# A change to a kernel

A Trainium2 kernel in Tile. Each change is traced through the code before it is run; then its result is given, and at the end why.

## The inputs

From the reference program:

~~~python
D_MODEL = 1024
BATCH = 1
SEQ = 1024
DEPTH = 2
D_MIX = D_MODEL
A_WIDTH = D_MIX // 2
A_GROUPS = 8
A_GDIM = A_WIDTH // A_GROUPS
CHUNK = 128
B_HEADS = 8
HEAD_DIM = (D_MIX - A_WIDTH) // B_HEADS
B_WIDTH = B_HEADS * HEAD_DIM
IDX_HEADS = 8
IDX_DIM = HEAD_DIM
TOPK_MAX = 256
Q_BLOCK = 128
ROPE_THETA = 10000.0
LN_EPS = 1e-5
ALPHA = (2.0 * DEPTH) ** 0.25
BETA = (8.0 * DEPTH) ** -0.25
SPLITS = (A_WIDTH, A_WIDTH, A_WIDTH, B_WIDTH, HEAD_DIM, HEAD_DIM, B_WIDTH,
          IDX_HEADS * IDX_DIM, IDX_DIM, IDX_HEADS)
D_IN = sum(SPLITS)
SPLIT_POINTS = tuple(int(p) for p in np.cumsum(SPLITS)[:-1])
DEPTH_2 = 1
N_HEADS = 8
N_KV_HEADS = 2
HEAD_DIM_2 = 64
GQA_GROUP = N_HEADS // N_KV_HEADS
ATTN_DIM = N_HEADS * HEAD_DIM_2
KV_DIM = N_KV_HEADS * HEAD_DIM_2
WINDOW = 128
ATTN_BLOCK = 128
ROT_DIM = HEAD_DIM_2 // 4
ROPE_THETA_2 = 500000.0
CONV_DIM = D_MODEL // 2
CONV_WIDTH = 3
PROJ_WIDTH = sum(SPLIT_SIZES)
N_GROUPS = 4
EXPERTS_PER_GROUP = 8
TOP_K = 2
def setup_inputs(seed=0):
    out = dict(first_inputs(seed))
    for name, value in second_inputs(seed + 1).items():
        if name != "x":
            out[name + "_2"] = value
    return out
def setup_inputs(seed=0):
    import zlib
    import numpy as np
    out = dict(_drawn_inputs(seed))
    spreads = {}
    factors = {'v_norm_g': 4.411,
     'v_norm_b': 4.388,
     'b_spatial': 3.148,
     'q_norm_g_2': 8.0,
     'k_norm_g_2': 8.0,
     'attn_sink_2': 8.0,
     'conv_b_2': 3.174,
     'b_router_group_2': 2.817,
     'b_router_expert_2': 6.383}
    for name, (base, spread) in spreads.items():
        noise = np.random.default_rng([zlib.crc32(name.encode()), seed]).standard_normal(out[name].shape)
        drawn = base * np.exp(spread * noise) if base else spread * noise
        out[name] = __import__('jax').numpy.asarray(drawn.astype(out[name].dtype))
    for name, factor in factors.items():
        out[name] = (out[name] * factor).astype(out[name].dtype)
    return out
~~~

## The kernel

This version passes the check below. Parts that the changes do not touch are left out, as marked.

~~~python
import math
from contextlib import ExitStack
import numpy as np
import concourse.bass as bass
import concourse.tile as tile
from concourse import mybir
from concourse._compat import with_exitstack
FT = mybir.dt.float32
FR = mybir.dt.float32r
BF = mybir.dt.bfloat16
I32 = mybir.dt.int32
I16 = mybir.dt.int16
U32 = mybir.dt.uint32
U16 = mybir.dt.uint16
F16 = mybir.dt.float16
AF = mybir.ActivationFunctionType
OP = mybir.AluOpType
AX = mybir.AxisListType
DVE = mybir.EngineType.DVE
SP = mybir.EngineType.SP
S = 1024
D = 1024
NT = 8
ALPHA = (2.0 * 2) ** 0.25
BIG = 1e30
SL = 96
NE = 32
# ... lines 28 to 32 left out
def tile_hybrid(ctx, tc, I, out):
    nc = tc.nc
    V, A, G, T = nc.vector, nc.scalar, nc.gpsimd, nc.tensor
    const = ctx.enter_context(tc.tile_pool(name="const", bufs=1))
    keep = ctx.enter_context(tc.tile_pool(name="keep", bufs=1))
    stage = ctx.enter_context(tc.tile_pool(name="stage", bufs=2))
    small = ctx.enter_context(tc.tile_pool(name="small", bufs=3))
    banks = {}
    psum2 = ctx.enter_context(tc.tile_pool(name="psum2", bufs=2, space=PSUM))
    def bank_plan(big, half, sm, tr, sc=0):
# ... lines 43 to 60 left out
    mhalf = const.tile([128, 16], FT, name="mhalf")
    V.memset(mhalf, -0.5)
    X = keep.tile([128, NT, 2, 512], FT, name="X")
# ... lines 64 to 83 left out
    def split(hi, lo, src, which="pool", sub=None):
# ... lines 85 to 90 left out
        return (sub or V).tensor_tensor(lo, src, hi.bitcast(FT), op=OP.subtract)
# ... lines 92 to 100 left out
    def wstage_(loads, k0, mul):
# ... lines 102 to 107 left out
        for src, w in loads:
# ... lines 109 to 114 left out
        hi = stage.tile([128, 2, 256], FR, name="whi", bufs=2)
        lo = stage.tile([128, 2, 256], FR, name="wlo", bufs=2)
# ... lines 117 to 143 left out
    def step(q):
# ... lines 145 to 150 left out
        ns, cost = ns if isinstance(ns, tuple) else (ns, 0.0)
# ... lines 152 to 186 left out
    def dense_nat(n, KT, lhs, tiles, evac, bgt=1300.0):
        nb = (len(tiles) + 3) // 4
        ps = [bank([128, 4, 256], "big") for _ in range(nb)]
        for k0 in range(0, KT, 2):
            hi, lo = wnext()
# ... lines 192 to 202 left out
    def dense_T(KT, rhs, evac, bgt=1300.0):
        ps = [bank([128, 1024], "big") for _ in range(2)]
        for k0 in range(0, KT, 2):
            hi, lo = wnext()
            for f in range(2):
                for kk in range(2):
                    k = k0 + kk
                    for h in range(2):
                        c = slice(h * 512, (h + 1) * 512)
                        mm3(ps[f][:, c], hi[:, kk, f * 128:(f + 1) * 128], lo[:, kk, f * 128:(f + 1) * 128],
# ... lines 213 to 217 left out
    def dense_T1(KT, rhs, evac, bgt=1300.0):
        ps = [None, None]
        for k0 in range(0, KT, 4):
            hi, lo = wnext()
            hi, lo = (x.rearrange("p a b -> p (a b)").rearrange("p (k c) -> p k c", c=128) for x in (hi, lo))
            for h in range(2):
                c = slice(h * 512, (h + 1) * 512)
                if k0 == 0:
                    ps[h] = bank([128, 512], "half")
                for kk in range(4):
                    k = k0 + kk
                    mm3(ps[h], hi[:, kk], lo[:, kk], rhs(k, 0)[:, c], rhs(k, 1)[:, c], start=(k == 0),
# ... lines 230 to 233 left out
    def load_row(dst, src, n):
        nc.sync.dma_start(dst, rows_of(src, n))
    def rms_tile(x, dst, g, scr):
        ss = small.tile([128, 1], FT, name="ss", bufs=8)
        A.activation(scr, x, AF.Square, accum_out=ss)
        ms = small.tile([128, 1], FT, name="ms", bufs=8)
        V.tensor_scalar(ms, ss, 1.0 / D, None, op0=OP.mult)
# ... lines 241 to 264 left out
    small1 = b1.enter_context(tc.tile_pool(name="small1", bufs=3))
    rows = b1.enter_context(tc.tile_pool(name="rows", bufs=1))
    big = b1.enter_context(tc.tile_pool(name="big1", bufs=2))
    att = b1.enter_context(tc.tile_pool(name="att", bufs=1))
    tmp = b1.enter_context(tc.tile_pool(name="tmp", bufs=2))
    xs = [dram.tile([S, D], FT, name=f"xs{i}") for i in range(2)]
    cosT = rows.tile([128, NT, 32], FT, name="cosT")
    sinT = rows.tile([128, NT, 32], FT, name="sinT")
    def rope_tables(after):
        posi = small1.tile([128, NT], I32, name="posi", bufs=1)
        d = nc.sync.dma_start(posi, bass.AP(tensor=I["positions"].tensor, offset=I["positions"].offset,
                                        ap=[[1, 128], [128, NT]]), allow_slow_non_contiguous=True)
        follow(d, after.ins.name, "not beside the first modulation rows")
        posf = small1.tile([128, NT], FT, name="posf", bufs=1)
        V.tensor_copy(posf, posi)
        invf = small1.tile([128, 32], FT, name="invf", bufs=1)
        load_row(invf, I["c_invf"], 32)
        w_ = [tmp.tile([128, NT, 64], FT, name="ang", tag="s2") for _ in range(2)]
        ang, kk, r = w_[0][:, :, 0:32], w_[1][:, :, 0:32], w_[1][:, :, 32:64]
# ... lines 284 to 287 left out
        for which, q in ((sinT, 0.0), (cosT, 0.25)):
            V.tensor_scalar(kk, ang, 1.0 / (2 * math.pi), q, op0=OP.mult, op1=OP.add)
            V.tensor_scalar(kk, kk, MAGIC, None, op0=OP.add)
            V.tensor_scalar(kk, kk, MAGIC, None, op0=OP.subtract)
# ... lines 292 to 297 left out
    cb = rows.tile([128, NT], FT, name="cb")
    def silu_c(c8):
        cc = bank([128, NT], "sm")
        T.transpose(cc, c8, ident[0:NT, 0:NT])
        th = small1.tile([128, NT], FT, name="cct", bufs=1)
        A.activation(th, cc, AF.Tanh, scale=0.5)
        V.scalar_tensor_tensor(th, th, 1.0, cc, op0=OP.add, op1=OP.mult)
        V.tensor_scalar(cb, th, 0.5, None, op0=OP.mult)
    def row4(name):
        return tmp.tile([128, D], FT, name=name, tag="w4", bufs=4)
    FP = ((1, 1), (1, 1), (1, 1), (1, 1))
# ... lines 309 to 315 stand in the diff
        cols = tmp.tile([128, 2, 2, 8], FT, name="cols", tag="s2")
        bcol, mcol = cols[:, 0], cols[:, 1]
        V.tensor_copy(bcol.rearrange("p a c -> p (a c)"), pb)
        V.tensor_scalar(bcol[:, 1, :], bcol[:, 1, :], 1.0, None, op0=OP.add)
        def products(c, n, e):
            accs = {}
            w_ = 128 * n
# ... lines 323 to 329 stand in the diff
                    raw = tmp.tile([128, kn, w_], FT, name="adaw", **FB[fb[0] % len(FB)])
                    fb[0] += 1
                    nc.sync.dma_start(raw, I["w_ada"][0, k0 * 128:(k0 + kn) * 128, c0:c0 + w_]
                                      .rearrange("(k p) c -> p k c", p=128))
                    for kk in range(kn):
                        k = k0 + kk
                        r, m = raw[:, kk, :], cb[:, k:k + 1]
                        if e[part] == "m":
                            T.matmul(pr, m, r, start=k == 0, stop=k == 7)
                        elif k == 0:
                            V.tensor_scalar(acc, r, m, None, op0=OP.mult)
                        else:
                            V.scalar_tensor_tensor(acc, r, m, acc, op0=OP.mult, op1=OP.add)
                if e[part] == "m":
                    A.activation(acc[0:1], pr, AF.Copy)
            return c, n, e, accs
        def use(c, n, e, accs):
            pm = bank([128, 2, n], "sm")
            for part in (1, 0):
                for cc in range(n):
                    np_ = 1 if e[part] == "m" else 128
                    T.matmul(pm[:, part, cc:cc + 1], accs[part][0:np_, cc * 128:(cc + 1) * 128], onesf[0:np_],
                             start=(part, cc) == (1, 0), stop=True, skip_group_check=True)
            r = V.tensor_tensor(mcol[:, :, c:c + n], pm, bcol[:, :, c:c + n], op=OP.add)
            for cc in range(c, c + n):
                for b in range(2):
                    ps = bank([128, 4, 128], "tr")
                    for j in range(4):
# ... lines 358 to 364 stand in the diff
                        A.activation(y, pv, AF.Identity, scale=mcol[:, 1, cc:cc + 1], bias=mcol[:, 0, cc:cc + 1])
                    else:
                        V.tensor_scalar(y, pv, mcol[:, 1, cc:cc + 1], mcol[:, 0, cc:cc + 1], op0=OP.mult, op1=OP.add)
                    (G if FP[cc // 2][b] else V).tensor_tensor(hT[1][:, cc, ts], y, hT[0][:, cc, ts].bitcast(FT), op=OP.subtract)
            return r
        last = None
        for grp in GRP:
            accs = products(*grp)
            if last:
                use(*last)
            last = accs
        return use(*last)
    FY = ((0, 1), (0, 1), (0, 1), (0, 0))
    GRP = ((0, 2, "vv"), (2, 2, "vv"), (4, 2, "vv"), (6, 2, "vv"))
    modd = dram.tile([6, D], FT, name="modd")
    ADA, SG1, SG2, SG3 = 650.0, 1400.0, 700.0, 700.0
# ... lines 381 to 389 stand in the diff
                                      .rearrange("(k p) c -> p k c", p=128))
                follow(d, after.ins.name, "not beside the first products")
                for kk in range(2):
                    if k + kk == 0:
                        V.tensor_scalar(acc, raw[:, 0, :], cb[:, 0:1], None, op0=OP.mult)
                    else:
                        V.scalar_tensor_tensor(acc, raw[:, kk, :], cb[:, k + kk:k + kk + 1], acc, op0=OP.mult, op1=OP.add)
                    yield ADA, ADC
            yield 1500.0
            ps = bank([128, 512], "sm")
            T.matmul(ps[0:1], onesf, acc, start=True, stop=True)
            yield 1500.0
            V.scalar_tensor_tensor(bt, ps[0:1], add, bt, op0=OP.add, op1=OP.add)
            if part == 2:
                V.tensor_scalar(bt, bt, 0.5 / ALPHA, None, op0=OP.mult)
            r = 3 * l + part
            nc.sync.dma_start(modd[r:r + 1, h * 512:(h + 1) * 512], bt)
            yield 100.0
    def mod_row(dst, l, part):
        load_row(dst, modd[3 * l + part], D)
    def run(g):
        for _ in g:
            pass
    def norm(dst, x, eps=1e-5):
        mv = stats(x, D)
        rs = small1.tile([128, 1], FT, name="rs", bufs=8)
        rsqrt(rs, mv[:, 1:2], eps, 1)
        nb = small1.tile([128, 1], FT, name="nb", bufs=8)
        V.scalar_tensor_tensor(nb, mv[:, 0:1], -1.0, rs, op0=OP.mult, op1=OP.mult)
        A.activation(dst, x, AF.Identity, scale=rs[:, 0:1], bias=nb[:, 0:1])
# ... lines 420 to 424 left out
        e.tensor_tensor(y, y, add, op=OP.add)
    def to_T(src, t, hi, lo, n, half=None):
        for b in range(n // 4) if half is None else (half,):
            ps = bank([128, 4, 128], "tr")
            for j in range(4):
                T.transpose(ps[:, j, :], src[:, (b * 4 + j) * 128:(b * 4 + j + 1) * 128], ident)
            d = (slice(None), slice(b * 4, b * 4 + 4), slice(t * 128, (t + 1) * 128))
            A.activation(hi[d], ps, AF.Copy)
            V.tensor_tensor(lo[d], ps, hi[d].bitcast(FT), op=OP.subtract)
    def rope(dst, src, t, H, eng):
        if t is None:
# ... lines 436 to 441 left out
        eng.tensor_tensor(tb[:, :, a], src[:, :, b], sw, op=OP.mult)
        eng.tensor_tensor(tb[:, :, b], src[:, :, a], sw, op=OP.mult)
        for c in (a, b):
            eng.tensor_tensor(dst[:, :, c], src[:, :, c], cw, op=OP.mult)
        eng.tensor_tensor(dst[:, :, a], dst[:, :, a], tb[:, :, a], op=OP.subtract)
        eng.tensor_tensor(dst[:, :, b], dst[:, :, b], tb[:, :, b], op=OP.add)
    def stack_T(hh, ll, src):
        for b in range(2):
            ps = bank([128, 4, 128], "tr")
            for j in range(4):
                T.transpose(ps[:, j, :], src[:, b * 4 + j, :, :].rearrange("p a d -> p (a d)"), ident)
# ... lines 453 to 455 left out
            V.tensor_tensor(ll[:, d], pv, hh[:, d].bitcast(FT), op=OP.subtract)
    def heads_T(src, pool, bufs):
        ps = bank([128, 4, 128], "tr")
        for j in range(4):
            T.transpose(ps[:, j, :], src[:, j * 128:(j + 1) * 128], ident)
        r = []
        for g in range(2):
            q = pool.tile([128, 4, 128], FR, name=f"qT{g}", tag="qT", bufs=bufs)
            hi, lo = slice(64 * g, 64 * g + 64), slice(64 - 64 * g, 128 - 64 * g)
            A.activation(q[hi], ps[hi], AF.Copy)
            V.tensor_tensor(q[lo], ps[hi], q[hi].bitcast(FT), op=OP.subtract)
# ... lines 467 to 470 left out
    cbias = att.tile([128, 256], BF, name="cbias")
    def causal_bias():
        z = tmp.tile([128, 256], FT, name="s2")
        G.memset(z, 0.0)
        G.affine_select(cbias, z, pattern=[[-1, 256]], compare_op=OP.is_ge, fill=-BIG, base=128,
                        channel_multiplier=1)
    def layer(l, xin, hT=None):
        if hT is None:
            hT = [big.tile([128, 8, S], FR, name="s32") for _ in range(2)]
# ... lines 480 to 482 left out
        sfp = X[:, :, 1, 0:224]
# ... lines 484 to 489 left out
        kst = [att.tile([128, S], FR, name=f"kst{i}") for i in range(2)]
        kist = [tmp.tile([128, S], FR, name=f"kist{i}", tag="k4", bufs=2) for i in range(2)]
        for c0, c1, st in ((152, 352, kist), (0, 224, kst)):
            kr = X[:, :, 1, c1:c1 + 128].rearrange("p t (a d) -> p t a d", a=2)
# ... lines 494 to 496 left out
        vst = att.tile([128, NT, 128], FR, name="vst")
        A.activation(vst[:, :, 0:64], sfp[:, :, 64:128], AF.Copy)
        V.tensor_tensor(vst[:, :, 64:128], sfp[:, :, 64:128], vst[:, :, 0:64].bitcast(FT), op=OP.subtract)
        widx = att.tile([128, NT, 8], FT, name="widx")
        V.tensor_scalar(widx, sfp[:, :, 216:224], 8 ** -0.5, None, op0=OP.mult)
        Z = att.tile([128, 6, 512], FT, name="Z")
        def ev_qi(c):
            def f(t, ps):
                A.activation(Z[:, t - 2:t, c * 256:(c + 1) * 256], ps, AF.Copy)
# ... lines 506 to 517 stand in the diff
        def select(i):
            z = i % 2
            n = 128 * (i + 1)
            npart, w_ = parts(n)
            qf = Z[:, i - 2, :]
            qv = qf.rearrange("p (h d) -> p h d", d=64)
            rope(qv, qv, i, 8, G)
            yield 0.0, True, 4500.0, 0.0
            sc = tmp.tile([128, n], FT, name="s4")
            qT = heads_T(qf, tmp, 4)
            headed.add(i)
            yield 1200.0, True, 0.0, 0.0
            for g in range(2):
                for j in range(4):
                    h = 2 * j + g
                    for p in range(npart):
                        ps = bank([128, 512], "sm")
# ... lines 535 to 541 stand in the diff
                            V.tensor_scalar(d, rel[:, :w_], widx[:, i, h:h + 1], None, op0=OP.mult)
                        else:
# ... lines 544 to 601 stand in the diff
            thr = small1.tile([128, 1], I32, name=f"thr{z}", bufs=1)
            V.tensor_scalar(thr, cand, 65536.0, None, op0=OP.mult)
            V.tensor_tensor(thr, thr, ci, op=OP.bitwise_or)
            thr = thr.bitcast(FT)
            cnt = small1.tile([128, 1], FT, name=f"cnt{z}")
# ... lines 607 to 624 stand in the diff
            T.matmul(pf[0:1, a:b], ones, fl[:, a:b], start=True, stop=True)
            f1 = small1.tile([1, 1], FT, name="f1", bufs=1)
            V.tensor_reduce(f1, pf[0:1, a:b], axis=AX.X, op=OP.add)
            fi = small1.tile([1, 1], I32, name="fi", bufs=1)
            V.tensor_scalar(fi, f1, 0.5, None, op0=OP.is_ge)
# ... lines 630 to 655 stand in the diff
        now[0] = dve[0] = 0.0
        streams.extend([stream(x), 0.0, False] for x in ((2, 4, 6), (3, 5, 7)))
        def ev_c(sl, c, scale=1.0):
            def f(t, ps):
                A.activation(X[:, t:t + 2, sl, c * 256:(c + 1) * 256], ps, AF.Copy, scale=scale)
            return f
        for c in range(2):
            dense_nat(256, 8, lhs, range(NT), ev_c(0, c))
        def sgu():
# ... lines 665 to 667 left out
            wmh = tmp.tile([128, 8, 128], FR, name="wmh", tag="w4", bufs=4)
            wml = tmp.tile([128, 8, 128], FR, name="wml", tag="w4", bufs=4)
            ws = tmp.tile([128, 8, 128], FT, name="ws", tag="w4", bufs=4)
            nc.sync.dma_start(ws, I["w_spatial"][l].rearrange("g t s -> t g s"))
            G.affine_select(ws, ws, pattern=[[0, 8], [-1, 128]], compare_op=OP.is_ge, fill=0.0, base=0,
                            channel_multiplier=1)
            bs = small1.tile([128, 8], FT, name="bs", bufs=1)
            nc.sync.dma_start(bs, I["b_spatial"][l].rearrange("g t -> t g"), allow_slow_non_contiguous=True)
            mvs = small1.tile([128, NT, 2], FT, name="mvs", bufs=1)
            for t in range(NT):
                st = small1.tile([128, 6], FT, name="bst1")
                V.bn_stats(st, X[:, t, 0, :])
                V.bn_aggr(mvs[:, t, :], st)
                yield 700.0, 650.0
            rsv = small1.tile([128, NT], FT, name="rsv", bufs=1)
            rsqrt(rsv, mvs[:, :, 1], 1e-5, NT)
            nbv = small1.tile([128, NT], FT, name="nbv", bufs=1)
            V.scalar_tensor_tensor(nbv, mvs[:, :, 0], -1.0, rsv, op0=OP.mult, op1=OP.mult)
            for t in range(NT):
                xv = X[:, t, 0, :]
                A.activation(xv, xv, AF.Identity, scale=rsv[:, t:t + 1], bias=nbv[:, t:t + 1])
                G.tensor_tensor(xv, xv, vg[:, 0, :], op=OP.mult)
                G.tensor_tensor(xv, xv, vg[:, 1, :], op=OP.add)
                yield SG1
            to_T(ws.rearrange("p g s -> p (g s)"), 0, wmh, wml, 8)
            yield 1300.0, 1200.0
            vss = {}
            for g in range(9):
                if g < 8:
                    vs = vss[g] = tmp.tile([128, 2, NT, 64], FR, name="vs", tag="w4", bufs=4)
                    split(vs[:, 0], vs[:, 1], X[:, :, 0, g * 64:(g + 1) * 64], "act", G)
                    yield SG2
# ... lines 700 to 705 left out
                xu = X[:, :, 1, g * 64:(g + 1) * 64]
                V.scalar_tensor_tensor(xu, ps, bs[:, g:g + 1], xu, op0=OP.add, op1=OP.mult)
                yield SG3, 660.0
# ... lines 709 to 714 left out
        def heads(t):
            qTs[t] = heads_T(X[:, t, 0, :], tmp, 4)
        free, taken = [], {}
        def front(u):
            t, g, pr = units[u]
            n = 128 * (t + 1)
            npart, w_ = parts(n)
            if (g, pr) == (0, 0):
                heads(t)
            bia = cbias[:, 128:256] if t == 0 else (cbias if t == 1 else bias[t])
# ... lines 725 to 727 left out
            else:
                P = taken[u] = [free.pop(0) for _ in range(2)]
            Ps[u] = P
            sm = small1.tile([128, 2], FT, name="psum_")
            for hh in range(2):
                j = 2 * pr + hh
                mx = small1.tile([128, 2], FT, name="mx")
                for p in range(npart):
                    c = slice(p * w_, (p + 1) * w_)
                    ps = bank([128, 512], "sc" if banks["sc"] else "sm")
                    for a in range(2):
                        T.matmul(ps[:, :w_], qTs[t][g][:, j, :], kst[a][:, c], start=a == 0, stop=a == 1)
                    V.tensor_tensor_reduce(P[hh][:, c], ps[:, :w_], bia[:, c], -0.125, mx[:, 0:1] if p else 3e38,
                                           OP.add, OP.min, mx[:, p:p + 1])
                Pv = P[hh][:, :n]
                A.activation(Pv, Pv, AF.Exp, bias=mx[:, npart - 1:npart], scale=-1.0, accum_out=sm[:, hh:hh + 1])
            rc = small1.tile([128, 2], FT, name="rc")
# ... lines 745 to 747 left out
        def back(u):
# ... lines 749 to 753 left out
            for j0 in range(0, t + 1, 2):
# ... lines 755 to 762 left out
                else:
                    pt2 = tmp.tile([128, 2, 2, 256], FR, name="pt2", tag="w4", bufs=4)
# ... lines 765 to 767 left out
                V.tensor_tensor(ptl[:, :jn], pv[:, :jn], pth[:, :jn].bitcast(FT), op=OP.subtract)
# ... lines 769 to 774 left out
            if pr == 1:
                yb = X[:, t, 0, :].rearrange("p (f c) -> p f c", f=4)
# ... lines 777 to 782 left out
        def attend():
            while done[0] < len(units):
                u = done[0]
                while fronts[0] < len(units):
# ... lines 787 to 792 left out
                    yield 200.0 + 1000.0 * (t + 1) / 4, 200.0 + 270.0 * (t + 1)
                if fronts[0] > u:
                    back(u)
                    done[0] += 1
                    yield 200.0 + 1000.0 * (t + 1) / 4, 200.0 + 270.0 * (t + 1)
                else:
                    yield 700.0
        for c in range(2):
            dense_nat(256, 8, lhs, range(NT), ev_c(0, c))
        def ropes():
            for t in range(NT):
                qv = X[:, t, 0, :].rearrange("p (h d) -> p h d", d=64)
                rope(qv, qv, t, 8, G)
                yield 3000.0
# ... lines 807 to 809 left out
        def ev_za(c):
            def f(t, ps):
                xa = X[:, t:t + 2, 1, c * 256:(c + 1) * 256]
# ... lines 813 to 818 left out
        ztd = dram.tile([128, 4, S], FT, name=f"ztd{l}")
        def ev_zb(f):
            def f_(h, ps):
                th = tmp.tile([128, 512], FT, name="s2")
                with tc.high_priority(offset=ZP):
                    A.activation(th, ps, AF.Tanh, scale=0.5)
# ... lines 825 to 832 left out
        for f in range(4):
            dense_T1(8, lambda k, a: hT[a][:, k, :], ev_zb(f), ZBB)
            if f == RA:
                bg_until(lambda: {4, 5} <= set(bias))
# ... lines 837 to 841 left out
        gate = [stage.tile([128, 512], FT, name="gate", tag="whi", bufs=2) for _ in range(2)]
        for h in range(2):
            load_row(gate[h], modd[3 * l + 2, h * 512:(h + 1) * 512], 512)
        wo = [big.tile([128, 2, 4, S], FR, name="s32") for _ in range(2)]
        def load_wo():
            for h in range(2):
                hs = slice(h * 512, (h + 1) * 512)
                for k in range(8):
                    raw = stage.tile([128, 512], FT, name="wraw", bufs=3)
                    nc.sync.dma_start(raw, I["w_out"][l, k * 128:(k + 1) * 128, hs])
                    w_ = wo[k // 4]
                    split(w_[:, 0, k % 4, hs], w_[:, 1, k % 4, hs], raw, "act", V if k % 4 in WOV else G)
                    yield WOY
        bg_until(lambda: {6, 7} <= scored)
        ln = [tmp.tile([128, 2, 512], FT, name="ln", tag="k4", bufs=2) for _ in range(2)]
# ... lines 857 to 860 left out
            load_row(shift, I["norm1_g_2"][0], D)
        else:
            scale1 = row4("scale1")
            mod_row(shift, 1, 0)
            mod_row(scale1, 1, 1)
        bg_until(lambda: 7 in bias)
# ... lines 867 to 878 stand in the diff
            late[:] = [LATE, d.ins.name]
            ps = bank([128, 4, 128], "tr")
            for j in range(4):
                T.transpose(ps[:, j, :], X[:, t, 1, j * 128:(j + 1) * 128], ident)
            ya = split_T(ps, "ya")
            yb = X[:, t, 0, :].rearrange("p (f c) -> p f c", f=4)
            V.tensor_tensor(yb, yb, zt, op=OP.mult)
            return ya, split_T(yb, "yb"), rt
        def fin2(t, ya, yb, rt):
            z = rt
            for h in range(2):
                hs = slice(h * 512, (h + 1) * 512)
                py = bank([128, 512], "half")
                for i, (hi, lo) in enumerate((ya, yb)):
                    for k in range(4):
                        mm3(py, hi[:, k, :], lo[:, k, :], wo[i][:, 0, k, hs], wo[i][:, 1, k, hs],
# ... lines 895 to 912 left out
        for _ in range(WOE):
            next(wo_, None)
        pend, halfway, seen = list(range(done[0] // 4)), [], done[0]
        while True:
            with tc.high_priority(offset=HATT):
                if next(att_, None) is None:
# ... lines 919 to 937 left out
            fin2(t, *fin1(t))
        bank_plan(2, 0, 2, 2)
        return xout
    ones = const.tile([128, 1], BF, name="ones")
    V.memset(ones, 1.0)
    onesf = const.tile([128, 1], FT, name="onesf")
# ... lines 944 to 952 stand in the diff
    silu_c(c8)
    causal_bias()
    for t in range(NT):
        norm(Xf[:, t, :], Xf[:, t, :])
    hT0 = [big.tile([128, 8, S], FR, name="s32") for _ in range(2)]
    rope_tables(first_h(hT0))
# ... lines 959 to 961 left out
    keep2 = ctx.enter_context(tc.tile_pool(name="keep2", bufs=1))
# ... lines 963 to 965 left out
    tmp2 = b2.enter_context(tc.tile_pool(name="tmp2", bufs=2))
    small2 = b2.enter_context(tc.tile_pool(name="small2", bufs=3))
    hT = [big2.tile([128, 8, S], FR, name="s32") for _ in range(2)]
# ... lines 969 to 973 left out
    attnf = f16.tile([128, 4, S], FT, name="attnf", tag="f16")
    convf = f16.tile([128, 4, S], FT, name="convf", tag="f16")
# ... lines 976 to 979 left out
    def ev_q2(dst, c0):
        def f(t, ps):
            A.activation(X[:, t:t + 2, dst, c0:c0 + 256], ps, AF.Copy)
# ... lines 983 to 993 left out
    wbias = att2.tile([128, 384], BF, name="wbias")
    wz = tmp2.tile([128, 384], FT, name="s2")
    G.memset(wz, 0.0)
    G.affine_select(wz[:, 0:128], wz[:, 0:128], pattern=[[1, 128]], compare_op=OP.is_ge, fill=-BIG, base=0,
                    channel_multiplier=-1)
    G.affine_select(wz[:, 256:384], wz[:, 256:384], pattern=[[-1, 128]], compare_op=OP.is_ge, fill=-BIG, base=0,
                    channel_multiplier=1)
    V.tensor_copy(wbias, wz)
    kst2 = [[att2.tile([128, S], FR, name=f"kst2_{j}{a}") for a in range(2)] for j in range(2)]
    vst2 = [att2.tile([128, NT, 128], FR, name=f"vst2_{j}") for j in range(2)]
# ... lines 1004 to 1008 left out
    def kv_prep():
        for j in range(2):
            vv = X[:, :, 1, 128 + 64 * j:192 + 64 * j]
            A.activation(vst2[j][:, :, 0:64], vv, AF.Copy)
            V.tensor_tensor(vst2[j][:, :, 64:128], vv, vst2[j][:, :, 0:64].bitcast(FT), op=OP.subtract)
        k = X[:, :, 1, 0:128].rearrange("p t (h d) -> p t h d", d=64)
        sq = X[:, :, 1, 256:384].rearrange("p t (h d) -> p t h d", d=64)
        G.tensor_tensor(sq, k, k, op=OP.mult)
        yield 3000.0
        ss = small2.tile([128, NT, 2], FT, name="kss", bufs=1)
        V.tensor_reduce(ss, sq, axis=AX.X, op=OP.add)
        V.tensor_scalar(ss, ss, 1.0 / 64, None, op0=OP.mult)
        rs = small2.tile([128, NT, 2], FT, name="krs", bufs=1)
        rsqrt(rs.rearrange("p t h -> p (t h)"), ss.rearrange("p t h -> p (t h)"), 1e-6, 16)
        yield 2000.0
        V.tensor_tensor(k, k, rs[:, :, :, None].to_broadcast([128, NT, 2, 64]), op=OP.mult)
        G.tensor_tensor(k, k, kg2[:, None, None, :].to_broadcast([128, NT, 2, 64]), op=OP.mult)
        yield 3000.0
# ... lines 1027 to 1029 left out
        yield 2000.0
        for j in range(2):
            kd = X[:, :, 1, 256 + 128 * j:384 + 128 * j].rearrange("p t (r d) -> p t r d", r=2)
            A.activation(kd[:, :, 0, :], k[:, :, j, :], AF.Copy)
            A.activation(kd[:, :, 1, :], k[:, :, j, :], AF.Copy)
            yield 1000.0
            stack_T(kst2[j][0], kst2[j][1], kd)
            yield 1500.0
    def q_prep(t):
        q = X[:, t, 0, :].rearrange("p (h d) -> p h d", d=64)
        ss = small2.tile([128, 8], FT, name="qss")
        sq = tmp2.tile([128, 8, 64], FT, name="s2")
        G.tensor_tensor(sq, q, q, op=OP.mult)
        V.tensor_reduce(ss, sq, axis=AX.X, op=OP.add)
        V.tensor_scalar(ss, ss, 1.0 / 64, None, op0=OP.mult)
        rs = small2.tile([128, 8], FT, name="qrs")
        rsqrt(rs, ss, 1e-6, 8)
# ... lines 1047 to 1081 left out
        V.tensor_tensor(sm, sm, mx, op=OP.add)
# ... lines 1083 to 1185 left out
    for br, src in enumerate((convf, attnf)):
# ... lines 1187 to 1226 left out
    G.iota(iot32, pattern=[[1, 32]], base=0, channel_multiplier=0, allow_small_or_imprecise_dtypes=True)
    rev = keep2.tile([128, 8], FT, name="rev")
    G.iota(rev, pattern=[[-1, 8]], base=8, channel_multiplier=0, allow_small_or_imprecise_dtypes=True)
    pcol1 = keep2.tile([128, 1], FT, name="pcol1")
    G.iota(pcol1, pattern=[[0, 1]], base=1, channel_multiplier=1, allow_small_or_imprecise_dtypes=True)
    kbase = keep2.tile([128, NT, 2], FT, name="kbase")
    G.iota(kbase, pattern=[[128, NT], [0, 2]], base=0, channel_multiplier=0, allow_small_or_imprecise_dtypes=True)
    iot128 = keep2.tile([128, 128], BF, name="iot128")
    G.iota(iot128, pattern=[[1, 128]], base=0, channel_multiplier=0, allow_small_or_imprecise_dtypes=True)
    lim = keep2.tile([128, NLIM], FT, name="lim")
    G.iota(lim, pattern=[[SL, NLIM]], base=SL, channel_multiplier=0, allow_small_or_imprecise_dtypes=True)
# ... lines 1238 to 1240 left out
    G.affine_select(tri, onesm, pattern=[[1, 128]], compare_op=OP.is_ge, fill=0.0, base=-1, channel_multiplier=-1)
    OHc = keep2.tile([128, 2, 32], BF, name="OHc")
    V.memset(OHc, 0.0)
    pos = keep2.tile([128, NT, 2], FT, name="pos")
# ... lines 1245 to 1254 left out
    def route(t, lg):
# ... lines 1256 to 1259 left out
        V.tensor_reduce(gm, gl, axis=AX.X, op=OP.max)
# ... lines 1261 to 1264 left out
        V.tensor_reduce(rg, og, axis=AX.X, op=OP.max)
# ... lines 1266 to 1300 left out
        ed, den, gt = f("ed", [2]), f("den", [2]), f("gt", [2, 2])
        A.activation(ed, m[:, :, 1], AF.Exp)
        V.tensor_reduce(pg, eg, axis=AX.X, op=OP.add)
        V.scalar_tensor_tensor(den, ed, 1.0, pg, op0=OP.add, op1=OP.mult)
# ... lines 1305 to 1345 left out
    for t in range(NT):
# ... lines 1347 to 1358 left out
        for _ in range(PRE[t]):
# ... lines 1360 to 1370 left out
        pl = bank([128, 64], "sm")
# ... lines 1372 to 1380 left out
    cnt = keep2.tile([128, NE], FT, name="cnt")
# ... lines 1382 to 1385 left out
    mo = ctx.enter_context(tc.tile_pool(name="moe", bufs=1))
    rt = ctx.enter_context(tc.tile_pool(name="route", bufs=1))
    listed = []
    def lists(pl=None):
        if pl is None:
            pl = bank([128, 512], "sm")
# ... lines 1392 to 1407 left out
        return G.indirect_dma_start(out=XG[b][0:SL], out_offset=None, in_=h2d,
                             in_offset=bass.IndirectOffsetOnAxis(ap=tcol, axis=0), bounds_check=S - 1, oob_is_err=False)
    def split_e(raw):
        w_ = mo.tile([128, 2, 8 * 256], FR, name="ew", bufs=3)
# ... lines 1412 to 1448 left out
        py = bank([SL, 2, 512], "big")
# ... lines 1450 to 1457 left out
        return G.indirect_dma_start(out=out, out_offset=bass.IndirectOffsetOnAxis(ap=ycol, axis=0), in_=yt,
                                    in_offset=None, bounds_check=S - 1, oob_is_err=False, compute_op=OP.add)
# ... lines 1460 to 1498 left out
        G.iota(iov, pattern=[[1, NOV]], base=0, channel_multiplier=0, allow_small_or_imprecise_dtypes=True)
        V.tensor_tensor(ovx, bc(cum[:, None, :], [128, NOV, NE]), bc(iov[:, :, None], [128, NOV, NE]), op=OP.is_le)
        V.tensor_reduce(ex, ovx, axis=AX.X, op=OP.add)
        V.tensor_tensor(ovx, ovx, bc(nbk[:, None, :], [128, NOV, NE]), op=OP.mult)
        V.tensor_reduce(sh, ovx, axis=AX.X, op=OP.add)
        V.tensor_tensor(sh, sh, iov, op=OP.subtract)
# ... lines 1505 to 1558 left out
~~~

## The check

Each version is built for the chip and then run in the instruction-level simulator with its race detector on. The run must end, and the outputs must be finite and agree with the reference within bounds. A version can fail by a data race, a semaphore race, a deadlock, NaN or inf, wrong values, a read of memory that it has not written, or a refusal by the build. The simulator fills memory that was never written with NaN and refuses most reads of bytes that still belong to an earlier tile. Tile gives a tile its slot at its first write; tiles of one tag take their slots in the order in which the code first writes them, while other ready work may be reordered; a deadlock over slots is found when the kernel is built.

## Change 1, to the kernel above

~~~diff
--- before.py
+++ after.py
@@ -309,7 +309,7 @@
     FB = 4 * [dict(tag="w4", bufs=4)] + 2 * [dict(tag="s4")] + 2 * [dict(tag="k4", bufs=2)]
     fb = [0]
     def first_h(hT):
-        bt = tmp.tile([16, 128], FT, name="badat", tag="r2", bufs=7)
+        bt = tmp.tile([16, 128], FT, name="badat", tag="r2", bufs=6)
         nc.sync.dma_start(bt, I["b_ada"][0, 0:2 * D].rearrange("(c p) -> c p", p=128))
         pb = bank([128, 16], "sm")
         T.transpose(pb, bt, ident[0:16, 0:16])
@@ -323,7 +323,7 @@
             kn = 8 // n
             for part in (1, 0):
                 c0 = part * D + c * 128
-                acc = accs[part] = tmp.tile([128, w_], FT, name="acc", tag="r2", bufs=7)
+                acc = accs[part] = tmp.tile([128, w_], FT, name="acc", tag="r2", bufs=6)
                 if e[part] == "m":
                     pr = bank([1, w_], "sm")
                 for k0 in range(0, 8, kn):
@@ -358,7 +358,7 @@
                         T.transpose(ps[:, j, :], Xf[:, 4 * b + j, cc * 128:(cc + 1) * 128], ident)
                     ts = slice(b * 512, (b + 1) * 512)
                     pv = ps.rearrange("p a b -> p (a b)")
-                    y = tmp.tile([128, 512], FT, name="yT", tag="r2", bufs=7)
+                    y = tmp.tile([128, 512], FT, name="yT", tag="r2", bufs=6)
                     A.activation(hT[0][:, cc, ts], pv, AF.Identity, scale=mcol[:, 1, cc:cc + 1],
                                  bias=mcol[:, 0, cc:cc + 1])
                     if FY[cc // 2][b]:
@@ -381,9 +381,9 @@
     def ada_late(l, part, add, after):
         for h in range(2):
             c0 = part * D + h * 512
-            bt = tmp.tile([1, 512], FT, name="bt", tag="r2", bufs=7)
+            bt = tmp.tile([1, 512], FT, name="bt", tag="r2", bufs=6)
             nc.sync.dma_start(bt, I["b_ada"][l:l + 1, c0:c0 + 512])
-            acc = tmp.tile([128, 512], FT, name="ada", tag="r2", bufs=7)
+            acc = tmp.tile([128, 512], FT, name="ada", tag="r2", bufs=6)
             for k in range(0, 8, 2):
                 raw = tmp.tile([128, 2, 512], FT, name="adaw", tag="w4", bufs=4)
                 d = nc.sync.dma_start(raw, I["w_ada"][l, k * 128:(k + 2) * 128, c0:c0 + 512]
@@ -506,12 +506,11 @@
             return f
         for c in range(2):
             dense_nat(256, 8, lhs, range(2, NT), ev_qi(c))
-        bias, bias_, kept = {}, {}, {}
+        bias, bias_ = {}, {}
         fl = small1.tile([128, 6], BF, name="fl", bufs=1)
         scd = dram.tile([128, 6, S], FT, name=f"scd{l}")
-        junk = tmp.tile([128, S], BF, name="junk", tag="r2", bufs=7)
         headed, scored = set(), set()
-        def count(src, thr, op, z):
+        def count(src, thr, op, z, junk):
             cnt = small1.tile([128, 1], FT, name=f"cnt{z}")
             V.tensor_scalar(junk[:, :src.shape[1]], src, thr, 0.0, op0=op, op1=OP.add, accum_out=cnt)
             return cnt
@@ -535,7 +534,7 @@
                         for a in range(2):
                             T.matmul(ps[:, :w_], qT[g][:, j, :], kist[a][:, p * w_:(p + 1) * w_], start=a == 0,
                                      stop=a == 1)
-                        rel = tmp.tile([128, 512], FT, name="rel", tag="r2", bufs=7)
+                        rel = tmp.tile([128, 512], FT, name="rel", tag="r2", bufs=6)
                         A.activation(rel[:, :w_], ps[:, :w_], AF.Relu, scale=0.125)
                         d = sc[:, p * w_:(p + 1) * w_]
                         if h == 0:
@@ -544,58 +543,80 @@
                             V.scalar_tensor_tensor(d, rel[:, :w_], widx[:, i, h:h + 1], d, op0=OP.mult, op1=OP.add)
                         yield 60.0 + 1.04 * w_, False, 0.0, 2 * w_ / 2.4
             scored.add(i)
+            code = tmp.tile([128, n], I16, name="code", tag="r2", bufs=6)
+            ss = small1.tile([128, 1], FT, name=f"cnt{z}")
+            A.activation(code.bitcast(BF), sc, AF.Square, accum_out=ss)
+            sq = small1.tile([128, 1], FT, name=f"xb{z}")
+            V.tensor_scalar(sq, ss, 1.0 / (n * 250.0 ** 2), 1e-30, op0=OP.mult, op1=OP.max)
+            scl = small1.tile([128, 1], FT, name=f"few{z}", bufs=1)
+            G.tensor_tensor(scl, sq, mhalf[:, :1], op=OP.pow)
             G.affine_select(sc[:, n - 128:n], sc[:, n - 128:n], pattern=[[-1, 128]], compare_op=OP.is_ge,
                             fill=-3e38, base=0, channel_multiplier=1)
-            up = tmp.tile([128, n], I16, name="up", tag="r2", bufs=7)
+            A.activation(code, sc, AF.Identity, scale=scl[:, 0:1], bias=near[:, 0:1])
+            nc.sync.dma_start(scd[:, i - 2, :n], sc)
+            gt = bias_[i] = att.tile([128, n], BF, name=f"bias{i}")
+            yield 300.0, False, 2500.0 + n, 0.0
+            cand = None
+            for b in range(12 if i == 2 else 9, -1, -1):
+                x = small1.tile([128, 1], FT, name=f"xb{z}")
+                cnt = count(code, cand[:, 0:1] if cand is not None else 0.0, OP.is_ge, z, gt)
+                V.tensor_scalar(x, cnt, 256.0, -float(2 ** b), op0=OP.is_lt, op1=OP.mult)
+                c2 = small1.tile([128, 1], FT, name=f"cand{z}")
+                V.tensor_scalar(c2, x, 2.0 ** (b - 1) if b else 0.0, cand[:, 0:1] if cand is not None else 0.0,
+                                op0=OP.add, op1=OP.add)
+                cand = c2
+                yield 360.0 + .52 * n, False, 0.0, 0.0
+            cnt = count(code, cand[:, 0:1], OP.is_gt, z, gt)
+            K2 = small1.tile([128, 1], FT, name=f"K2{z}", bufs=1)
+            V.tensor_scalar(K2, cnt, -1.0, 256.0, op0=OP.mult, op1=OP.add)
+            V.tensor_scalar(fl[:, i - 2:i - 1], K2, 8.0, None, op0=OP.is_gt)
+            V.scalar_tensor_tensor(sc, gt, -1e38, sc, op0=OP.mult, op1=OP.add)
+            yield 400.0 + 1.3 * n, False, 0.0, 0.0
+            m8 = small1.tile([128, 8], FT, name=f"m8{z}", bufs=1)
+            V.max(m8, sc)
+            thr = nth(m8, K2, z)
+            V.tensor_scalar(e8_[z], m8, thr[:, 0:1], 0.0, op0=OP.is_gt, op1=OP.add, accum_out=cnt)
+            V.tensor_scalar(K2, cnt, -1.0, K2[:, 0:1], op0=OP.mult, op1=OP.add)
+            pl = tmp.tile([128, n], F16, name="pl", tag="r2", bufs=6)
+            V.scalar_tensor_tensor(pl, sc, thr[:, 0:1], place[:, :n], op0=OP.is_equal, op1=OP.mult)
+            yield 500.0 + 1.1 * n, False, 0.0, 0.0
+            V.max(m8, pl)
+            last = nth(m8, K2, z)
+            V.scalar_tensor_tensor(gt, sc, thr[:, 0:1], gt, op0=OP.is_gt, op1=OP.add)
+            yield 300.0 + 1.2 * n, False, 0.0, 0.0
+            V.scalar_tensor_tensor(gt, pl, last[:, 0:1], gt, op0=OP.is_ge, op1=OP.add)
+            V.tensor_scalar(gt, gt, 0.5, -BIG, op0=OP.is_lt, op1=OP.mult)
+            yield 200.0 + .9 * n, False, 0.0, 0.0
+            bias[i] = gt
+        e8_ = [small1.tile([128, 8], FT, name=f"e8{z}", bufs=1) for z in range(2)]
+        def nth(m8, k, z):
+            r = small1.tile([128, 1], FT, name=f"lcand{z}", bufs=2)
+            V.scalar_tensor_tensor(e8_[z], rank8, k[:, 0:1], m8, op0=OP.is_equal, op1=OP.mult)
+            V.tensor_reduce(r, e8_[z], axis=AX.X, op=OP.add)
+            return r
+        def halves(i, sc, up, lw, gt):
+            n = 128 * (i + 1)
+            cnt, x, pos, few, K, cand, c = (small1.tile([128, 1], FT, name=f"half{j}", bufs=1) for j in range(7))
+            def search(src, K, cand, top):
+                for b in range(top, -1, -1):
+                    V.tensor_scalar(gt, src, cand[:, 0:1], 0.0, op0=OP.is_ge, op1=OP.add, accum_out=cnt)
+                    V.tensor_scalar(x, cnt, K[:, 0:1], -float(2 ** b), op0=OP.is_lt, op1=OP.mult)
+                    V.scalar_tensor_tensor(cand, x, 2.0 ** (b - 1) if b else 0.0, cand, op0=OP.add, op1=OP.add)
             V.tensor_copy(up, sc.bitcast(I16)[:, 1:2 * n:2])
-            yield 100.0 + .55 * n, False, 0.0, 0.0
-            cnt = count(up, 0.0, OP.is_ge, z)
-            pos = small1.tile([128, 1], FT, name=f"pos{z}", bufs=1)
+            V.tensor_scalar(gt, up, 0.0, 0.0, op0=OP.is_ge, op1=OP.add, accum_out=cnt)
             V.tensor_scalar(pos, cnt, 256.0, None, op0=OP.is_ge)
-            few = small1.tile([128, 1], FT, name=f"few{z}", bufs=1)
             V.scalar_tensor_tensor(few, cnt, 256.0, cnt, op0=OP.is_lt, op1=OP.mult)
-            K = small1.tile([128, 1], FT, name=f"K{z}", bufs=1)
             V.tensor_scalar(K, pos, float(256 - (n - 255)), float(n - 255), op0=OP.mult, op1=OP.add)
             V.tensor_tensor(K, K, few, op=OP.add)
-            cand = small1.tile([128, 1], FT, name=f"cand{z}")
             V.tensor_scalar(cand, pos, 32768.0, -16384.0, op0=OP.mult, op1=OP.add)
-            yield 700.0 + .52 * n, False, 0.0, 0.0
-            for b in range(14, -1, -1):
-                x = small1.tile([128, 1], FT, name=f"xb{z}")
-                cnt = count(up, cand[:, 0:1], OP.is_ge, z)
-                V.tensor_scalar(x, cnt, K[:, 0:1], -float(2 ** b), op0=OP.is_lt, op1=OP.mult)
-                c2 = small1.tile([128, 1], FT, name=f"cand{z}")
-                V.scalar_tensor_tensor(c2, x, 2.0 ** (b - 1) if b else 0.0, cand, op0=OP.add, op1=OP.add)
-                cand = c2
-                yield 360.0 + .52 * n, False, 0.0, 0.0
-            K2, lw = lower(i, sc, up, K, cand, z)
-            m8 = small1.tile([128, 8], FT, name=f"m8{z}", bufs=1)
-            V.max(m8, lw)
-            V.tensor_scalar(fl[:, i - 2:i - 1], K2, 8.0, None, op0=OP.is_gt)
-            yield 400.0 + 2.7 * n, False, 0.0, 0.0
-            c = small1.tile([128, 1], FT, name=f"lcand{z}", bufs=1)
-            e8 = small1.tile([128, 8], FT, name=f"e8{z}", bufs=1)
-            V.scalar_tensor_tensor(e8, rank8, K2[:, 0:1], m8, op0=OP.is_equal, op1=OP.mult)
-            V.tensor_reduce(c, e8, axis=AX.X, op=OP.add)
-            gt = bias_[i] = att.tile([128, n], BF, name=f"bias{i}")
-            kept[i] = small1.tile([128, 2], FT, name=f"kept{i}", bufs=1)
-            V.tensor_copy(kept[i][:, 0:1], K)
-            V.tensor_copy(kept[i][:, 1:2], cand)
-            nc.sync.dma_start(scd[:, i - 2, :n], sc)
-            yield 600.0, False, 0.0, 0.0
-            for cost in choose(sc, gt, c, cand, z):
-                yield cost, False, 0.0, 0.0
-            bias[i] = gt
-        def lower(i, sc, up, K, cand, z, lw=None):
-            n = 128 * (i + 1)
-            cnt = count(up, cand[:, 0:1], OP.is_gt, z)
-            K2 = small1.tile([128, 1], FT, name=f"K2{z}", bufs=1)
-            V.tensor_tensor(K2, K, cnt, op=OP.subtract)
-            if lw is None:
-                lw = tmp.tile([128, n], U16, name="lw", tag="r2", bufs=7)
+            search(up, K, cand, 14)
+            V.tensor_scalar(gt, up, cand[:, 0:1], 0.0, op0=OP.is_gt, op1=OP.add, accum_out=cnt)
+            V.tensor_tensor(K, K, cnt, op=OP.subtract)
             V.scalar_tensor_tensor(lw, up, cand[:, 0:1], sc.bitcast(U16)[:, 0:2 * n:2], op0=OP.is_equal, op1=OP.mult)
-            return K2, lw
-        def choose(sc, gt, c, cand, z, eq=None, pre=None):
+            V.memset(c, 32768.0)
+            search(lw, K, c, 15)
+            return c, cand
+        def choose(sc, gt, c, cand, z, eq, pre):
             n = sc.shape[1]
             ci = small1.tile([128, 1], I32, name=f"ci{z}", bufs=1)
             V.tensor_copy(ci, c)
@@ -607,18 +628,12 @@
             V.tensor_scalar(gt, sc, thr[:, 0:1], 0.0, op0=OP.is_gt, op1=OP.add, accum_out=cnt)
             need = small1.tile([128, 1], FT, name=f"need{z}", bufs=1)
             V.tensor_scalar(need, cnt, -1.0, 256.0, op0=OP.mult, op1=OP.add)
-            yield 500.0 + 1.1 * n
-            if eq is None:
-                eq = tmp.tile([128, n], BF, name="eq", tag="r2", bufs=7)
-                pre = tmp.tile([128, n], F16, name="pre", tag="r2", bufs=7)
             V.tensor_scalar(eq, sc, thr[:, 0:1], None, op0=OP.is_equal)
             V.tensor_tensor_scan(pre, ones[:, 0:1].to_broadcast([128, n]), eq, 0.0, op0=OP.mult, op1=OP.add)
-            yield 200.0 + 1.6 * n
             V.tensor_scalar(pre, pre, need[:, 0:1], None, op0=OP.is_le)
             V.tensor_tensor(eq, eq, pre, op=OP.mult)
             V.tensor_tensor(gt, gt, eq, op=OP.add)
             V.tensor_scalar(gt, gt, -1.0, BIG, op0=OP.add, op1=OP.mult)
-            yield 300.0 + 1.6 * n
         def recheck(tiles):
             a, b = tiles[0] - 2, tiles[-1] - 1
             pf = bank([128, 512], "sm")
@@ -630,26 +645,16 @@
             many = nc.values_load(fi[0:1, 0:1], engines=(DVE, SP), min_val=0, max_val=1)
             sct = tmp.tile([128, S], FT, name="sct", tag="w4", bufs=4)
             wt = [tmp.tile([128, 2, S], I16, name="wt", tag="w4", bufs=4) for _ in range(2)]
-            c = small1.tile([128, 1], FT, name="lcand0", bufs=1)
-            cnt = small1.tile([128, 1], FT, name="cnt0")
-            x = small1.tile([128, 1], FT, name="xl", bufs=1)
             for arm in tc.Switch({DVE: many, SP: many}, 2):
                 if arm == 1:
                     for i in tiles:
                         n = 128 * (i + 1)
-                        sc, cand = sct[:, :n], kept[i][:, 1:2]
+                        sc = sct[:, :n]
                         up, lw = wt[0][:, 0, :n], wt[0][:, 1, :n].bitcast(U16)
                         eq, pre = wt[1][:, 0, :n].bitcast(BF), wt[1][:, 1, :n].bitcast(F16)
                         nc.sync.dma_start(sc, scd[:, i - 2, :n])
-                        V.tensor_copy(up, sc.bitcast(I16)[:, 1:2 * n:2])
-                        K2, _ = lower(i, sc, up, kept[i][:, 0:1], cand, 0, lw)
-                        V.memset(c, 32768.0)
-                        for b in range(15, -1, -1):
-                            V.tensor_scalar(junk[:, :n], lw, c[:, 0:1], 0.0, op0=OP.is_ge, op1=OP.add, accum_out=cnt)
-                            V.tensor_scalar(x, cnt, K2[:, 0:1], -float(2 ** b), op0=OP.is_lt, op1=OP.mult)
-                            V.scalar_tensor_tensor(c, x, 2.0 ** (b - 1) if b else 0.0, c, op0=OP.add, op1=OP.add)
-                        for _ in choose(sc, bias_[i], c, cand, 0, eq, pre):
-                            pass
+                        c, cand = halves(i, sc, up, lw, bias_[i])
+                        choose(sc, bias_[i], c, cand, 0, eq, pre)
         def stream(tiles):
             for i in tiles:
                 yield from select(i)
@@ -867,12 +872,12 @@
         free.extend(tmp.tile([128, S], FT, name="P", tag="s4") for _ in range(2))
         xout = xs[l]
         def split_T(src, name):
-            hi = tmp.tile([128, 4, 128], FR, name=name + "h", tag="r2", bufs=7)
-            lo = tmp.tile([128, 4, 128], FR, name=name + "l", tag="r2", bufs=7)
+            hi = tmp.tile([128, 4, 128], FR, name=name + "h", tag="r2", bufs=6)
+            lo = tmp.tile([128, 4, 128], FR, name=name + "l", tag="r2", bufs=6)
             split(hi, lo, src, "act")
             return hi, lo
         def fin1(t):
-            zt = tmp.tile([128, 4, 128], FT, name="zt", tag="r2", bufs=7)
+            zt = tmp.tile([128, 4, 128], FT, name="zt", tag="r2", bufs=6)
             nc.sync.dma_start(zt, ztd[:, :, t * 128:(t + 1) * 128])
             rt = tmp.tile([128, D], FT, name="rt", tag="w4", bufs=4)
             d = nc.sync.dma_start(rt, xin[t * 128:(t + 1) * 128, :])
@@ -944,9 +949,15 @@
     V.memset(onesf, 1.0)
     rank8 = const.tile([128, 8], FT, name="rank8")
     G.iota(rank8, pattern=[[1, 8]], base=1, channel_multiplier=0, allow_small_or_imprecise_dtypes=True)
+    near = const.tile([128, 1], FT, name="near")
+    V.memset(near, 0.4995)
+    place_ = tmp.tile([128, S], FT, name="sc0", tag="s4")
+    G.iota(place_, pattern=[[-1, S]], base=S, channel_multiplier=0, allow_small_or_imprecise_dtypes=True)
+    place = rows.tile([128, S], F16, name="place")
+    V.tensor_copy(place, place_)
     whole_plan()
     x0 = I["x"].rearrange("b s d -> (b s) d")
-    c8 = tmp.tile([NT, 128], FT, name="c8", tag="r2", bufs=7)
+    c8 = tmp.tile([NT, 128], FT, name="c8", tag="r2", bufs=6)
     nc.sync.dma_start(c8, I["c"][0].rearrange("(k p) -> k p", p=128))
     for t in range(NT):
         nc.sync.dma_start(Xf[:, t, :], x0[t * 128:(t + 1) * 128, :])
~~~

### Trace

1. The hunks in the diff's order:
- Tag `r2` of `tmp` goes from `bufs=7` to `bufs=6` at each printed user (`badat`, `acc`, `yT`, `bt`, `ada`, `rel`, `yah/yal/ybh/ybl`, `zt`, `c8`).
- `junk` (an `r2` tile) and `kept` go. `count` takes its scratch as an argument.
- `select` replaces the 16-bit-half search by a search over int16 `code`, with scratch in `bias{i}`. It adds `pl`, `nth`, `e8_` and `place`.
- `lower` becomes `halves` (seven `half{j}` tiles). `choose` becomes a plain function.
- `recheck` calls `halves` and `choose` in the Switch arm.
- New constants: `near` in `const`, `place` in `rows`, and `place_` borrowing tag `s4`.

2. `r2` slots. Does 6 deadlock where 7 did not? Formerly `junk` held one slot from the first count to the last recheck, leaving 6 for the others, so the select phase has the same 6. Each stream holds `code` until `count(code, cand[:, 0:1], OP.is_gt, z, gt)`, then `pl`; `code` has no reader after that count, so the two never have to coexist. Two streams hold 2, `ada_late` holds `bt` and `ada`, and `rel` is transient: 5 of 6. The old code held up to `eq` and `pre` together per stream. No cycle appears here.

3. `r2` in the other phases. In `first_h`, two groups of `acc` make 4 and `yT` is a fifth; `badat` is released after its transpose. In `fin1`, `zt`, `yah`, `yal` are live, then `zt` has its last read in `V.tensor_tensor(yb, yb, zt, ...)` before `ybh` is first written: peak 4. A pending `ada_late` would make 6. The loop over `halfway` is partly left out; two complete `fin1` results outstanding would need 8, which 7 could not hold either. No failure is shown.

4. Space. `r2` loses 2048 B per partition and `place` ([128, 1024] F16) adds 2048 B. The `half` tiles and the second `lcand` buffers are small, and `kept`, `pos`, `K`, `xl` leave. `place_` is 4096 B, as are the largest of the existing `s4` tiles. Growth is about nil.

5. Writers of new names. `near` is memset before use. `place_` is written by `G.iota` and copied into `place`: values 1024 down to 1, all exact in fp16. `e8_[z]` is written in `nth` before it is reduced. `e8_` and `nth` are bound in `layer` before the streams are run. `mhalf` is memset to -0.5. Nothing is read unwritten.

6. Is `code` ordered correctly? `ss` sums squares of raw `sc`, then `sq = max(ss/(n*62500), 1e-30)`, and pow -0.5 gives `scl = 250/rms`. Next, `A.activation(code, sc, AF.Identity, scale=scl, bias=near)` is one fused multiply-add, monotone in `sc`, and conversion to int16 is monotone under rounding or truncation. The largest valid magnitude is rms·sqrt(1024)·250/rms = 8000, inside int16. Tile orders the two ACT writes, the GpSimd mask and the Vector reads, since all touch tracked tiles.

7. Masked keys. -3e38·scl can exceed fp32 and go to -inf before the int16 write. A saturating conversion gives -32768, below every candidate. A conversion giving 0 would count masked keys. The Trainium skill does not say which holds, so this remains a risk and not a finding.

8. Does the search range reach the threshold? For `b` from 9: the first trip gives cand = ±256, a middle trip at b = 5 adds +16 or -16, and b = 0 adds 0 or -1. The range is [-512, 511]. If the 256th largest is t > 0, then 256·t² ≤ n·rms², so with n = 1024, t ≤ 2·rms, a code near 500. On the low side, tile 3 row 0 has 385 valid keys, so 130 lie at or below t: |t| ≤ sqrt(512/130)·rms = 1.985·rms, code near -496. Both fit. Tile 2 row 0 has 257 valid keys and 2 at or below t: sqrt(384/2) = 13.86, code near -3464, and b from 12 reaches -4096. This closes; the special case for `i == 2` is what it needs.

9. Rank within the bin. The final cand is the greatest code with count ≥ 256, so `cnt` of codes above it is ≤ 255 and `K2` ≥ 1. `V.scalar_tensor_tensor(sc, gt, -1e38, sc, ...)` pushes the already chosen keys down; masked ones have gt = 0 and stay finite at -3e38. `V.max(m8, sc)` then gives the best 8 of the rest. If `K2` ≤ 8, `nth` picks the exact threshold: one product is nonzero and the others are finite times 0. With `K2` > 8, `fl` is set.

10. Ties. `cnt` becomes the number of `m8` above thr, and `K2` minus that is how many equal keys to take, 1 to 8. `pl` holds 1024 - j at equal keys, so its maxima are the earliest keys; `last` is at least 1 and zeros in `pl` never pass `is_ge`. `gt` is a sum of three disjoint sets, and `(gt < 0.5) * -BIG` gives 0 for chosen keys and -1e30 otherwise. This is the rule of the old `choose`: greater keys, then the first equal ones.

11. Does the DMA to `scd` take the intact scores? `nc.sync.dma_start(scd[:, i - 2, :n], sc)` is traced after the mask and before the -1e38 update. Tile puts the later write behind the DMA's read, so `recheck` reloads unspoiled scores.

12. `halves`. K and the starting cand follow the former formulas, `search(up, K, cand, 14)` runs the same 15 trips, and `K - cnt` with `lw` matches `lower`. `c` starts at 32768 with 16 trips, as before. The scratch `gt` is `bias_[i]`, rewritten by `choose` afterwards. The seven tiles have distinct names, and a later tile in the arm reuses them after the last reader. `choose` has no yield left, so the plain call executes its body.

13. Handles and operands. `cnt{z}`, `cand{z}` and `xb{z}` have 3 buffers, and each z belongs to one stream (2,4,6 or 3,5,7). `thr` and `last` are two `lcand{z}` tiles with `bufs=2`. `gt` is [128, n] BF and `count` slices n columns. GpSimd touches only SBUF. Accumulators are fp32 and are read as fp32. Vector operands start at partition 0, so the quadrant warning does not arise.

14. Weighing. No certain fault is found. The riskiest new access is the int16 `code` as a stand-in for the scores: the range bound of step 8 and `V.tensor_scalar(fl[:, i - 2:i - 1], K2, 8.0, None, op0=OP.is_gt)` close it, apart from the conversion of masked values in step 7. The expected result is a pass, with wrong values as the next likeliest.

Verdict before the run: it passes the check (chance of passing: 80 in 100).

### Result

The version produced NaN or inf.

~~~text
NonfiniteError: dt.float32@s4_1350_set:[[384, 128], [1, 384]]_scaled_and_biased has 8128 nonfinite elements, 16.536458333333336%
~~~

## Trying a fix

Step 7 named this overflow as a risk. The message's 8128 is 128·127/2, the masked triangle of tile 2's [128, 384] `sc`. A repair must scale before that fill and mask `code` in int16 range, which also avoids the conversion question.

~~~diff
--- before.py
+++ after.py
@@ -551,7 +551,9 @@
             scl = small1.tile([128, 1], FT, name=f"few{z}", bufs=1)
             G.tensor_tensor(scl, sq, mhalf[:, :1], op=OP.pow)
+            A.activation(code, sc, AF.Identity, scale=scl[:, 0:1], bias=near[:, 0:1])
+            cm = code[:, n - 128:n]
+            V.scalar_tensor_tensor(cm, cbias[:, 128:256], -16384.0, cm, op0=OP.max, op1=OP.add)
             G.affine_select(sc[:, n - 128:n], sc[:, n - 128:n], pattern=[[-1, 128]], compare_op=OP.is_ge,
                             fill=-3e38, base=0, channel_multiplier=1)
-            A.activation(code, sc, AF.Identity, scale=scl[:, 0:1], bias=near[:, 0:1])
             nc.sync.dma_start(scd[:, i - 2, :n], sc)
             gt = bias_[i] = att.tile([128, n], BF, name=f"bias{i}")
~~~

Unmasked scores scale to at most about 8000 in magnitude. `cbias[:, 128:256]` is 0 on valid keys and -1e30 on masked ones, so `max` gives 0 or -16384. Masked codes lie between about -24384 and -8384: inside int16 and below every candidate. `sc` still gets -3e38 before the DMA and `V.max`. No tile is added. The remaining risks are the mixed bf16 and int16 operands and a later fault in the new selection that the overflow hid. Chance of passing: 77 in 100.

The patched version passed the check.

The run confirms that the patch cures the overflow: `scl` now multiplies unmasked scores, and the mask enters `code` inside int16 range. The run does not bear on a chip, where the patched version was not run. The search, `pl` and `halves` stay as the change wrote them. It adds one Vector instruction on 128 columns per tile, and the mask of `sc` now follows the scaled activation that reads it. No other printed line scales the -3e38 fill this way. The "must" of the try is too strict: a fill small enough to stay finite under the largest scale would also remove the overflow, though it would leave the conversion to int16 open.

## Why change 1 failed

The rule is that a mask fill has to survive the scale of every activation that reads it. The largest fp32 is about 3.403e38, so -3e38 bears a factor of at most about 1.134. `scl` is 250 over the row's rms and passes that for any rms below about 220.

Before the change, the search read the upper and then the lower 16 bits of `sc` as integers, and the other uses compared or copied, so nothing scaled the fill.

On a chip the product overflows as well: the Trainium skill's page "ScalarE activation tables: per-element evaluation and per-set limits" has scale and bias applied as one fp32 multiply-add, with infinities then taking special results. What integer would have reached `code` is not settled here.

The trace in hindsight. Step 7 found the very product: "-3e38·scl can exceed fp32 and go to -inf before the int16 write." It then asked only what integer -inf would become, and left the matter as "a risk and not a finding". The infinity itself was the failure: the check fails a version by "NaN or inf", and here that covered an intermediate of an int16 result.

Step 6 had `scl` as 250/rms, but its size was never set against the room that fp32 leaves above 3e38, and the `1e-30` floor allows up to 1e15.

Step 6 bounded the valid scores at 8000 but not the masked ones that the same instruction reads. Step 14 then left open only "the conversion of masked values in step 7", not the product that overflows before it, and so expected a pass or wrong values. Step 9's finite -3e38 holds for `V.scalar_tensor_tensor`, which has no such scale. The search ranges of step 8 hold, and the patched version relies on them: its masked codes have to lie below every candidate, and they are below -4096 for tile 2 and below -512 for the others.

To carry over. When a change adds a scaled read of a tile holding a mask fill near the fp32 limit, multiply the fill by the largest scale that the code permits; under this check an infinite scaled and biased input of an activation fails even if the output type is an integer.
